# Decoder layer with attention, state-space mixer and gated convolutional feed-forward

A Trainium2 kernel in Tile, and a series of changes to it. Each change is traced through the code, then its result is given.

The kernel streams 384 weight units of `[P, UE]` through `Weights`: a DMA fills `raw`, ScalarE rounds it to `hi`, VectorE forms `lo`, and TensorE multiplies the split weights by split activations into PSUM. The mixer computes state-space and attention heads into `mT`; the output projection, a residual and a norm produce `xt` and `h2`; the gated convolutional feed-forward follows. At `deepen` a second pool adds weight slots, and `place` alternates units between the two pools. `rows_staggered` finishes token block 0 before block 1, and `cols_held` keeps eight weight units so that the feed-forward starts on block 0 while block 1 is still being normalised. The framework orders accesses from tracked dependencies and slot releases, and `tc.issue_after` adds placement edges on one engine.

## The inputs

The reference program's inputs, by name, type and shape:

~~~text
x: float32 [1, 256, 2048]
rel_bias: float32 [32, 8]
ln_mix_pre: float32 [1, 2048]
w_in: float32 [1, 2048, 5648]
ssm_conv_w: float32 [1, 4, 1536]
ssm_conv_b: float32 [1, 1536]
dt_bias: float32 [1, 16]
a_log: float32 [1, 16]
d_skip: float32 [1, 16]
ssm_norm_w: float32 [1, 1024]
w_out: float32 [1, 2048, 2048]
ln_mix_post: float32 [1, 2048]
ln_ffn_pre: float32 [1, 2048]
w_ffn_up: float32 [1, 2048, 11264]
ffn_conv_w: float32 [1, 3, 11264]
ffn_conv_b: float32 [1, 11264]
w_ffn_down: float32 [1, 5632, 2048]
ln_ffn_post: float32 [1, 2048]
~~~

## The kernel

This version passes the check below.

~~~python
from contextlib import ExitStack, nullcontext
import numpy as np
import concourse.bass as bass
import concourse.tile as tile
from concourse import mybir
from concourse._compat import with_exitstack
F32 = mybir.dt.float32
F32R = mybir.dt.float32r
I32 = mybir.dt.int32
BF16 = mybir.dt.bfloat16
AF = mybir.ActivationFunctionType
ALU = mybir.AluOpType
AX = mybir.AxisListType
PSUM = bass.MemoryType.PSUM
DRAM = bass.MemoryType.DRAM
P = 128
D = 2048
S = 256
NT = S // P
KT = D // P
H = 8
SH = 16
SG = 2
FF = 5632
NF = FF // P
HALF = NF // 2
EPS = 1e-6
NEG = -1e30
QSCALE = 128.0 ** -0.5
UE = 1024
RELW = 384
RAWB = 4
SPLB = 4
HOLD = 7
MORE = {"raw": 1, "whi": 4, "wlo": 3}
WARM = 16
PIECES = [(0, 256, 0), (1664, 2048, 1), (256, 640, 0), (640, 1152, 0), (1152, 1664, 0)]
V_MIXPOST, V_FFNPRE, V_FFNPOST, V_HEADS = 0, D, 2 * D, 3 * D
def f32(ap):
    return ap.bitcast(F32)
class Weights:
    def __init__(self, nc, pool, units):
        self.nc, self.pool, self.units = nc, pool, units
        self.fetched, self.ready, self.more, self.base, self.behind = 0, [], None, 0, 0
    def deepen(self, pool):
        self.more, self.base, self.behind = pool, self.fetched, 3
    def split(self, raw, hi, lo, i, s):
        nc = self.nc
        nc.sync.dma_start(out=raw[:, s], in_=self.units[i][:, s])
        nc.scalar.copy(hi[:, s], raw[:, s])
        nc.vector.tensor_tensor(lo[:, s], raw[:, s], f32(hi[:, s]), op=ALU.subtract)
    def place(self, i, n, bufs, dtype):
        pool = self.pool
        if self.more and (i - self.base) % (bufs + MORE[n]) < MORE[n]:
            pool, bufs = self.more, MORE[n]
        return pool.tile([P, UE], dtype, name=n, tag=n, bufs=bufs)
    def tiles(self, i):
        raw = self.place(i, "raw", RAWB, F32)
        hi, lo = (self.place(i, n, SPLB, F32R) for n in ("whi", "wlo"))
        self.ready.append((hi, lo))
        return raw, hi, lo, i
    def begin(self, n):
        self.fetched = n
        return [self.tiles(i) for i in range(n)]
    def fetch(self):
        if self.fetched < len(self.units):
            i = self.fetched
            self.fetched += 1
            self.split(*self.tiles(i), slice(0, UE))
    def tick(self):
        self.fetch()
        if self.behind:
            self.behind -= 1
            self.fetch()
    def take(self):
        while not self.ready:
            self.fetch()
        return self.ready.pop(0)
@with_exitstack
def decoder_layer(ctx, tc, x, xT, win, wdt, wout, wup, wdown, relb, vec, cols, mconv, fconv,
                  consts, onehot, out):
    nc = tc.nc
    ctx.enter_context(nc.allow_non_contiguous_dma(reason="overlapping rows of the bias table"))
    pers = ctx.enter_context(tc.tile_pool(name="pers", bufs=1))
    wp = ctx.enter_context(tc.tile_pool(name="wp", bufs=1))
    acc = ctx.enter_context(tc.tile_pool(name="acc", bufs=4, space=PSUM))
    msc = ctx.enter_context(tc.tile_pool(name="msc", bufs=4, space=PSUM))
    aux = nc.gpsimd.dma_start
    def row_bcast(off, n):
        return bass.AP(tensor=vec.tensor, offset=vec.offset + off, ap=[[0, P], [1, n]])
    def psum(name):
        return msc.tile([P, 512], F32, name=name, tag="m")
    def tok(t):
        return slice(t * P, (t + 1) * P)
    def chunk(c):
        return slice(c * 512, (c + 1) * 512)
    def rsqrt(a, meanwhile=None):
        w = a.shape[-1]
        y, q, r = (pers.tile([P, w], F32, name="rs" + n, tag=f"rs{n}{w}", bufs=4) for n in "yqr")
        nc.gpsimd.tensor_tensor(y, a, mhalf[:, :w], op=ALU.pow)
        if meanwhile:
            meanwhile()
        if w == 1:
            nc.vector.scalar_tensor_tensor(q, y, a, y, op0=ALU.mult, op1=ALU.mult)
        else:
            nc.vector.tensor_tensor(q, y, y, op=ALU.mult)
            nc.vector.tensor_tensor(q, q, a, op=ALU.mult)
        nc.vector.tensor_scalar(q, q, -0.5, 1.5, op0=ALU.mult, op1=ALU.add)
        nc.vector.tensor_tensor(r, y, q, op=ALU.mult)
        return r
    def mean_rsqrt(src, inv):
        w = src.shape[-1]
        a = pers.tile([P, w], F32, name="rsa", tag=f"rsa{w}", bufs=4)
        nc.vector.tensor_scalar(a, src, inv, EPS, op0=ALU.mult, op1=ALU.add)
        return rsqrt(a)
    def early_sum(parts):
        a, b = (pers.tile([P, 1], F32, name="es" + n, tag="es" + n, bufs=2) for n in "ab")
        nc.vector.tensor_reduce(a, parts, axis=AX.X, op=ALU.add)
        nc.vector.tensor_scalar(b, a, 1.0 / D, EPS, op0=ALU.mult, op1=ALU.add)
        return b
    def late_rsqrt(part, early, meanwhile):
        a = pers.tile([P, 1], F32, name="rsa", tag="rsa1", bufs=4)
        nc.vector.tensor_scalar(a, part, 1.0 / D, early, op0=ALU.mult, op1=ALU.add)
        return rsqrt(a, meanwhile)
    def along_tokens(dst, rs):
        ps = psum("prb")
        for t in range(NT):
            nc.tensor.transpose(ps[:, tok(t)], rs[t].to_broadcast([P, P]), ident)
        nc.scalar.copy(dst, ps[:, :S])
    junk = pers.tile([P, 512], F32, name="junk")
    def square_sum(dst, src):
        nc.scalar.activation(junk, src, AF.Square, accum_out=dst)
    def split_evac(dst, k, ts, ps):
        hi, lo = dst[:, k, 0, ts], dst[:, k, 1, ts]
        return (nc.scalar.copy(hi, ps).ins,
                nc.vector.tensor_tensor(lo, ps, f32(hi), op=ALU.subtract).ins)
    def split_scaled(dst, k, ts, src, w):
        hi, lo = dst[:, k, 0, ts], dst[:, k, 1, ts]
        nc.scalar.activation(hi, src, AF.Copy, scale=w)
        nc.vector.scalar_tensor_tensor(lo, src, w, f32(hi), op0=ALU.mult, op1=ALU.subtract)
    def cols_part(ps, w, aT, k, j):
        s = tok(j)
        nc.tensor.matmul(ps, w[0][:, s], aT[:, k, :, :], start=(k == 0), stop=False)
        end[0] = nc.tensor.matmul(ps[:, :S], w[1][:, s], aT[:, k, 0, :], start=False,
                                  stop=(k == KT - 1)).ins
    def cols_tok(ps, w, aT, k, j, t):
        s = tok(j)
        both = ps.rearrange("p (b c) -> p b c", b=2)[:, :, tok(t)]
        end[0] = nc.tensor.matmul(both, w[0][:, s], aT[:, k, :, tok(t)],
                                  start=(t == 0 and k == 0), stop=False).ins
        if t == NT - 1:
            end[0] = nc.tensor.matmul(ps[:, :S], w[1][:, s], aT[:, k, 0, :], start=False,
                                      stop=(k == KT - 1)).ins
        return end[0]
    def cols_sum(dst, ps):
        nc.scalar.copy(dst, ps[:, S:])
        nc.vector.tensor_tensor(dst, ps[:, :S], dst, op=ALU.add)
    pending, end = [], [None]
    def defer(units, fn, *args):
        pending.append([units, fn, args])
    def tick():
        ws.tick()
        for p in pending:
            p[0] -= 1
        due = [p for p in pending if p[0] <= 0]
        pending[:] = [p for p in pending if p[0] > 0]
        for _, fn, args in due:
            with tc.issue_after(end[0]):
                fn(*args)
    def cols_tile(ps, aT):
        for u in range(2):
            w = ws.take()
            for j in range(8):
                cols_part(ps, w, aT, u * 8 + j, j)
            tick()
    def cols_first(pss, aT, after):
        for k in range(KT):
            w = ws.take()
            for i, ps in enumerate(pss):
                cols_part(ps, w, aT, k, i)
            tick()
            after(k)
    def cols_held(pss, aT):
        w = []
        def first():
            w.extend(ws.take() for _ in range(2 * len(pss)))
            for k in range(KT):
                for i, ps in enumerate(pss):
                    yield cols_tok(ps, w[k // 8 * len(pss) + i], aT, k, k % 8, 0)
        def second(q):
            for i, ps in enumerate(pss):
                for k in range(q * 4, q * 4 + 4):
                    cols_tok(ps, w[k // 8 * len(pss) + i], aT, k, k % 8, 1)
                if q % 2:
                    tick()
        return first, second
    def col_psum():
        return acc.tile([P, 512], F32, name="pa", tag="a")
    def chunk_psums():
        return [acc.tile([P, 512], F32, name="pa", tag="a") for _ in range(NT)]
    def rows_part(ps, w, aT, k0, t, first, last):
        for j in range(2):
            s = chunk(j)
            a, b = aT[:, k0 + j, 0, tok(t)], aT[:, k0 + j, 1, tok(t)]
            nc.tensor.matmul(ps, a, w[0][:, s], start=(first and j == 0), stop=False)
            nc.tensor.matmul(ps, a, w[1][:, s], start=False, stop=False)
            end[0] = nc.tensor.matmul(ps, b, w[0][:, s], start=False,
                                      stop=(last and j == 1)).ins
    def rows_chunk(pss, aT, kts, first=True, last=True, done=None):
        n = len(kts)
        for i in range(n):
            w = ws.take()
            for t in range(NT):
                rows_part(pss[t], w, aT, kts[i], t, first and i == 0, last and i == n - 1)
            tick()
        if done:
            for t in range(NT):
                done(t, pss[t])
    def rows_staggered(pss, aT, kts, done, late, first=True):
        n = len(kts) - HOLD
        for i in range(n):
            w = ws.take()
            for t in range(NT):
                rows_part(pss[t], w, aT, kts[i], t, first and i == 0, False)
            tick()
        tail = [ws.take() for _ in range(HOLD)]
        for t in range(NT):
            for j in range(HOLD):
                rows_part(pss[t], tail[j], aT, kts[n + j], t, first and n + j == 0, j == HOLD - 1)
                if t == 1:
                    tick()
                    if j in late:
                        late[j]()
            done(t, pss[t])
    ws = Weights(nc, wp, [win[i] for i in range(win.shape[0])]
                 + [wout[i] for i in range(wout.shape[0])]
                 + [w for half in range(2)
                    for w in [wup[half * 88 + i] for i in range(88)]
                    + [wdown[half * 44 + i] for i in range(44)]])
    cstt = pers.tile([P, 2 * P + SH], F32, name="cst")
    ident, tri = (cstt[:, i * P:(i + 1) * P] for i in range(2))
    fold = cstt[:2 * SH, 2 * P:]
    ones = tri[:, P - 1:P]
    cw = pers.tile([P, 40], F32, name="cw")
    lnm, lnf, nw = cw[:, :KT], cw[:, KT:2 * KT], cw[:, 2 * KT:]
    mhalf = pers.tile([P, 2], F32, name="mhalf")
    nc.vector.memset(mhalf, -0.5)
    warm = pers.tile([P, 2], F32, name="warm")
    nc.scalar.activation(warm, mhalf, AF.Exp)
    rbc = pers.tile([P, S], F32, name="rbc", tag="rbc", bufs=1)
    zero = pers.tile([P, S], BF16, name="zero")
    nc.vector.memset(zero, 0.0)
    idle = psum("idle")
    for _ in range(WARM):
        nc.tensor.matmul(idle[:, :S], zero[:, :P], zero, start=True, stop=True)
    hT = pers.tile([P, KT, 2, S], F32R, name="hT", tag="h", bufs=1)
    with ExitStack() as mctx:
        mx = mctx.enter_context(tc.tile_pool(name="mx", bufs=1))
        mT = mx.tile([P, KT, 2, S], F32R, name="mT")
        with ExitStack() as actx:
            ax = actx.enter_context(tc.tile_pool(name="ax", bufs=1))
            dr = actx.enter_context(tc.tile_pool(name="dr", bufs=1, space=DRAM))
            xr = pers.tile([P, KT, S], F32, name="xr", tag="mm", bufs=1)
            nc.scalar.dma_start(out=cw, in_=cols)
            def load_x(g, n):
                nc.sync.dma_start(out=xr[:, g:g + n, :], in_=xT[:, g:g + n, :])
                for k in range(g, g + n):
                    split_scaled(hT, k, slice(0, S), xr[:, k, :], lnm[:, k:k + 1])
            wdr = ax.tile([P, KT, SH], F32, name="wdr")
            wd = ax.tile([P, KT, 2 * SH], F32R, name="wd")
            hv = ax.tile([P, 3, SH], F32, name="hv")
            mch = ax.tile([P, 12, 5], F32, name="mch")
            rb = ax.tile([33, H], F32, name="rb")
            oh = ax.tile([33, RELW], F32, name="oh", tag="rel", bufs=1)
            xsq = pers.tile([P, NT, D], F32, name="xsq", tag="xt", bufs=1)
            ssx = ax.tile([P, NT], F32, name="ssx")
            def load_small():
                nc.sync.dma_start(out=wdr, in_=wdt)
                nc.scalar.copy(wd[:, :, :SH], wdr)
                nc.vector.tensor_tensor(wd[:, :, SH:], wdr, f32(wd[:, :, :SH]), op=ALU.subtract)
                for dst, src in ((hv, row_bcast(V_HEADS, 48)), (mch, mconv), (cstt, consts),
                                 (rb, relb), (oh, onehot)):
                    nc.sync.dma_start(out=dst, in_=src)
                nc.vector.tensor_scalar(mch, mch, 0.5, None, op0=ALU.mult)
                nc.scalar.activation(aneg, hv[:, 1, :], AF.Exp)
                nc.vector.tensor_scalar(aneg, aneg, -1.0, None, op0=ALU.mult)
            def load_rows(t):
                nc.sync.dma_start(out=xsq[:, t, :], in_=x[0, tok(t), :])
                nc.scalar.activation(xsq[:, t, :], xsq[:, t, :], AF.Square,
                                     accum_out=ssx[:, t:t + 1])
            rr = ax.tile([P, NT], F32, name="rr")
            rh = ax.tile([P, NT], F32, name="rh")
            aneg = ax.tile([P, SH], F32, name="aneg")
            def token_rms():
                nc.vector.tensor_copy(rr, mean_rsqrt(ssx, 1.0 / D))
                nc.vector.tensor_scalar(rh, rr, 0.5, None, op0=ALU.mult)
            starts = ws.begin(4)
            load_x(0, 1)
            for c in range(2):
                ws.split(*starts[0], chunk(c))
            load_x(1, 1)
            ws.split(*starts[1], slice(0, UE))
            load_x(2, 2)
            for u in range(2, 4):
                ws.split(*starts[u], slice(0, UE))
            load_x(4, 2)
            def after(k):
                if k % 2 == 0 and k < 10:
                    load_x(6 + k, 2)
                elif k == 5:
                    load_small()
                elif k in (7, 9):
                    load_rows((k - 7) // 2)
                elif k == 13:
                    token_rms()
            pab = [psum("pab") for _ in range(4)] + [col_psum() for _ in range(4)]
            cols_first(pab, hT, after)
            pd = psum("pd")[:2 * SH, :S]
            for k in range(KT):
                nc.tensor.matmul(pd, wd[:, k, :], hT[:, k, 0, :], start=(k == 0), stop=False)
                nc.tensor.matmul(pd, wd[:, k, :], hT[:, k, 1, :], start=False,
                                 stop=(k == KT - 1))
            dsb = ax.tile([2 * SH, S], F32, name="dsb")
            nc.scalar.copy(dsb, pd)
            def small(name):
                return ax.tile([P, NT, SH], F32, name=name)
            dts, adt, acs, nacs = (small(n) for n in ("dts", "adt", "acs", "nacs"))
            dec, eacs = (ax.tile([P, SH], F32, name=n) for n in ("dec", "eacs"))
            rows = pers.tile([P, NT, SG, 8, P], F32, name="rows", tag="mm", bufs=1)
            acsT = ax.tile([2 * SH, NT, P], F32R, name="acsT")
            foldr = ax.tile([2 * SH, SH], F32R, name="foldr")
            def time_steps():
                e, s1, s2, q1, dxr = (small(n) for n in ("de", "ds", "dss", "dq", "dxr"))
                pdt = psum("pdt").rearrange("p (i c) -> p i c", c=SH)
                for t in range(NT):
                    nc.tensor.matmul(pdt[:, t, :], dsb[:, tok(t)], fold, start=True, stop=True)
                for t in range(NT):
                    nc.vector.scalar_tensor_tensor(dxr[:, t, :], pdt[:, t, :], rr[:, t:t + 1],
                                                   hv[:, 0, :], op0=ALU.mult, op1=ALU.add)
                nc.vector.scalar_tensor_tensor(e, dxr, -1.0, dxr, op0=ALU.mult, op1=ALU.min)
                nc.scalar.activation(e, e, AF.Exp)
                nc.vector.tensor_scalar(s1, e, 2.0, None, op0=ALU.add)
                nc.vector.reciprocal(s1, s1)
                nc.vector.tensor_tensor(s1, s1, e, op=ALU.mult)
                nc.vector.tensor_tensor(s2, s1, s1, op=ALU.mult)
                nc.vector.tensor_scalar(q1, s2, 2.0 / 17, 2.0 / 15, op0=ALU.mult, op1=ALU.add)
                for c in (13, 11, 9, 7, 5, 3, 1):
                    nc.vector.tensor_tensor(q1, q1, s2, op=ALU.mult)
                    nc.vector.tensor_scalar(q1, q1, 2.0 / c, None, op0=ALU.add)
                nc.vector.tensor_tensor(q1, q1, s1, op=ALU.mult)
                nc.vector.scalar_tensor_tensor(dts, dxr, 0.0, q1, op0=ALU.max, op1=ALU.add)
                nc.vector.tensor_tensor(adt, dts, aneg[:, None, :].to_broadcast([P, NT, SH]),
                                        op=ALU.mult)
            def decays():
                pc = psum("pc").rearrange("p (i c) -> p i c", c=SH)
                for t in range(NT):
                    nc.tensor.matmul(pc[:, t, :], tri, adt[:, t, :], start=True, stop=True)
                nc.tensor.matmul(pc[:, 2, :], ones.to_broadcast([P, P]), adt[:, 0, :], start=True,
                                 stop=True)
                nc.vector.tensor_copy(acs, pc[:, :NT, :])
                nc.vector.tensor_scalar(nacs, acs, -1.0, None, op0=ALU.mult)
                nc.vector.tensor_tensor(dec, pc[:, 2, :], acs[:, 0, :], op=ALU.subtract)
                nc.scalar.activation(dec, dec, AF.Exp)
                nc.scalar.activation(eacs, acs[:, 1, :], AF.Exp)
            def decay_rows():
                both = ax.tile([P, NT, 2, SH], F32R, name="both")
                hi, lo = both[:, :, 0, :], both[:, :, 1, :]
                nc.vector.tensor_copy(hi, acs)
                nc.vector.tensor_tensor(lo, acs, f32(hi), op=ALU.subtract)
                nc.vector.tensor_copy(foldr, fold)
                pat = psum("pat")
                for t in range(NT):
                    nc.tensor.transpose(pat[:2 * SH, tok(t)],
                                        f32(both[:, t, :, :].rearrange("p i h -> p (i h)")), ident)
                nc.vector.tensor_copy(acsT.rearrange("p t c -> p (t c)"), pat[:2 * SH, :S])
            def conv_mix(f, u, dst):
                wv = mch[:, f, :]
                c, th = (ax.tile([P, S], F32, name="cm" + n, tag="cv", bufs=5) for n in "ct")
                nc.vector.tensor_tensor(u, u, rbc, op=ALU.mult)
                nc.scalar.activation(c, u, AF.Identity, scale=wv[:, 3:4], bias=wv[:, 4:5])
                for sh in (1, 2, 3):
                    nc.vector.scalar_tensor_tensor(c[:, sh:], u[:, :S - sh], wv[:, 3 - sh:4 - sh],
                                                   c[:, sh:], op0=ALU.mult, op1=ALU.add)
                nc.scalar.activation(th, c, AF.Tanh)
                nc.vector.scalar_tensor_tensor(dst, th, 1.0, c, op0=ALU.add, op1=ALU.mult)
            bc = ax.tile([P, 4, S], F32, name="bc")
            xs = [ax.tile([P, 1024], F32, name=f"xs{t}") for t in range(NT)]
            btok = ax.tile([P, SG, P], F32, name="btok")
            cbT = ax.tile([P, NT, SG, P], F32, name="cbT")
            def b_and_c():
                pbt = psum("pbt").rearrange("p (g c) -> p g c", c=P)
                for g in range(SG):
                    nc.tensor.transpose(pbt[:, g, :], bc[:, g, :P], ident)
                nc.scalar.copy(btok, pbt[:, :SG, :])
                pcb = psum("pcb").rearrange("p (t g c) -> p t g c", t=NT, g=SG)
                for t in range(NT):
                    for g in range(SG):
                        nc.tensor.matmul(pcb[:, t, g, :], bc[:, g, tok(t)],
                                         bc[:, 2 + g, tok(t)], start=True, stop=True)
                mask = tri[:, None, None, :].to_broadcast([P, NT, SG, P])
                nc.vector.tensor_tensor(cbT, pcb, mask, op=ALU.mult)
            def x_tokens(f, xsT):
                px = psum("px")
                for t in range(NT):
                    nc.tensor.transpose(px[:, tok(t)], xsT[:, tok(t)], ident)
                for t in range(NT):
                    nc.scalar.copy(xs[t][:, tok(f)], px[:, tok(t)])
            def bias_rows():
                pr = psum("pr")
                nc.tensor.matmul(pr[:H, :RELW], rb, oh, start=True, stop=True)
                rv = ax.tile([H, RELW], F32, name="rv", tag="rel", bufs=1)
                nc.vector.tensor_copy(rv, pr[:H, :RELW])
                rd = dr.tile([H, RELW], F32, name="rd")
                aux(out=rd, in_=rv)
                aux(out=bias, in_=bass.AP(tensor=rd.tensor, offset=rd.offset,
                                          ap=[[1, P], [RELW, H], [1, S]]))
            bv = pers.tile([P, 2, D], F32, name="bv", tag="xt", bufs=1)
            bias = bv[:, 0, :].rearrange("p (h c) -> p h c", h=H)
            v = bv[:, 1, :].rearrange("p (t c) -> p t c", t=NT)
            def per_head(ap):
                return ap[:, :, None].to_broadcast([P, 8, 64])
            def heads(ap):
                return ap.rearrange("p (h d) -> p h d", d=64)
            prev = ax.tile([P, SG, 512], F32, name="prev")
            xcs = {}
            def ssd_decay(h):
                g, i = divmod(h, 8)
                pr = psum("pdr").rearrange("p (h t c) -> p h t c", h=2, t=NT)
                for k in range(2):
                    nc.tensor.matmul(pr[:, k].rearrange("p t c -> p (t c)"),
                                     foldr[:, h + k:h + k + 1].to_broadcast([2 * SH, P]),
                                     acsT.rearrange("p t c -> p (t c)"), start=True, stop=True)
                for k in range(2):
                    for t in range(NT):
                        nc.vector.tensor_scalar(rows[:, t, g, i + k, :], pr[:, k, t, :],
                                                nacs[:, t, h + k:h + k + 1], 0.0, op0=ALU.add,
                                                op1=ALU.min)
                for t in range(NT):
                    seg = rows[:, t, g, i:i + 2, :]
                    nc.scalar.activation(seg, seg, AF.Exp)
                defer(1, ssd_mask, g, i)
            def ssd_mask(g, i):
                for t in range(NT):
                    seg = rows[:, t, g, i:i + 2, :]
                    nc.vector.tensor_tensor(seg, seg,
                                            cbT[:, t, g, :][:, None, :].to_broadcast([P, 2, P]),
                                            op=ALU.mult)
            def ssd_inputs(t, g):
                hs = slice(g * 8, g * 8 + 8)
                xg = xs[t][:, chunk(g)]
                xc = ax.tile([P, 512], F32, name="xc", tag="xc", bufs=4)
                nc.vector.tensor_tensor(heads(xc), heads(xg), per_head(dts[:, t, hs]), op=ALU.mult)
                nc.vector.tensor_tensor(heads(xg), heads(xg), per_head(hv[:, 2, hs]), op=ALU.mult)
                xcs[t, g] = xc
                if t == 0:
                    xd = ax.tile([P, 512], F32, name="xd", tag="xc", bufs=4)
                    nc.vector.tensor_tensor(heads(xd), heads(xc), per_head(dec[:, hs]),
                                            op=ALU.mult)
                    xcs[g] = xd
            def ssd_diag(t, g):
                xg = xs[t][:, chunk(g)]
                py = psum("py")
                for i in range(8):
                    nc.tensor.matmul(py[:, i * 64:(i + 1) * 64], rows[:, t, g, i, :],
                                     xcs[t, g][:, i * 64:(i + 1) * 64], start=True, stop=True)
                nc.vector.tensor_tensor(xg, xg, py, op=ALU.add)
                if t == 0:
                    pst = psum("pst")
                    nc.tensor.matmul(pst, btok[:, g, :], xcs[g], start=True, stop=True)
                    nc.scalar.copy(prev[:, g, :], pst)
            def ssd_off(g):
                xg = xs[1][:, chunk(g)]
                po = psum("po")
                nc.tensor.matmul(po, bc[:, 2 + g, tok(1)], prev[:, g, :], start=True, stop=True)
                yo = ax.tile([P, 512], F32, name="yo", tag="xc", bufs=4)
                nc.vector.tensor_tensor(heads(yo), heads(po),
                                        per_head(eacs[:, g * 8:g * 8 + 8]), op=ALU.mult)
                nc.vector.tensor_tensor(xg, xg, yo, op=ALU.add)
            xsTs = [ax.tile([P, S], F32, name="xsT", tag="xsT", bufs=4) for _ in range(4)]
            for i in range(4):
                cols_sum(bc[:, i, :], pab[i])
            for i in range(4):
                cols_sum(xsTs[i], pab[4 + i])
            defer(1, along_tokens, rbc, [rr[:, t:t + 1] for t in range(NT)])
            defer(1, time_steps)
            defer(2, decays)
            for i in range(4):
                defer(3 + i, conv_mix, 8 + i, bc[:, i, :], bc[:, i, :])
            defer(8, b_and_c)
            defer(9, decay_rows)
            for f in range(4):
                defer(7 + 2 * f, conv_mix, f, xsTs[f], xsTs[f])
                defer(11 + 2 * f, x_tokens, f, xsTs[f])
            defer(14, bias_rows)
            for h in range(0, SH, 2):
                defer(15 + h, ssd_decay, h)
            for t in range(NT):
                defer(18 + t, ssd_inputs, t, 0)
            defer(24, ssd_diag, 0, 0)
            defer(26, ssd_diag, 1, 0)
            defer(27, ssd_off, 0)
            def v_out(c):
                def fn(t, ps):
                    nc.scalar.activation(v[:, t, chunk(c)], ps, AF.Copy, scale=rr[:, t:t + 1])
                return fn
            for c in range(2):
                rows_chunk(chunk_psums(), hT, range(0, KT, 2), done=v_out(c))
            for f in range(4, 8):
                pa = col_psum()
                cols_tile(pa, hT)
                xsT = ax.tile([P, S], F32, name="xsT", tag="xsT", bufs=4)
                cols_sum(xsT, pa)
                conv_mix(f, xsT, xsT)
                defer(4, x_tokens, f, xsT)
            for t in range(NT):
                defer(5 + t, ssd_inputs, t, 1)
            defer(10, ssd_diag, 0, 1)
            defer(12, ssd_diag, 1, 1)
            defer(13, ssd_off, 1)
            def gate(c):
                def fn(t, ps):
                    sz = ax.tile([P, 512], F32, name="sz", tag="sz", bufs=2)
                    nc.scalar.activation(sz, ps, AF.Tanh, scale=rh[:, t:t + 1])
                    nc.vector.scalar_tensor_tensor(sz, sz, 1.0, ps, op0=ALU.add, op1=ALU.mult)
                    gate_norm(c, t, sz)
                return fn
            def gate_norm(c, t, sz):
                y = xs[t][:, chunk(c)]
                nc.vector.scalar_tensor_tensor(y, sz, rh[:, t:t + 1], y, op0=ALU.mult,
                                               op1=ALU.mult)
                sg = ax.tile([P, 1], F32, name="sg", tag="sg", bufs=2)
                square_sum(sg, y)
                rg = mean_rsqrt(sg, 1.0 / 512)
                nc.vector.tensor_scalar(y, y, rg, None, op0=ALU.mult)
                defer(3, gate_out, c, t)
            def gate_out(c, t):
                y = xs[t][:, chunk(c)]
                pt = psum("pyt").rearrange("p (j c) -> p j c", c=P)
                for j in range(4):
                    nc.tensor.transpose(pt[:, j, :], y[:, tok(j)], ident)
                for j in range(4):
                    k = c * 4 + j
                    split_scaled(mT, 8 + k, tok(t), pt[:, j, :], nw[:, k:k + 1])
            def logits(h, qT, kT):
                lg = psum("lg")
                nc.tensor.matmul(lg[:, :S], qT[:, :P], kT, start=True, stop=True)
                nc.tensor.matmul(lg[:, S:S + P], qT[:, P:], kT[:, tok(0)], start=True, stop=True)
                pm = ax.tile([P, 3 * P], F32, name="pm", tag="pm", bufs=3)
                parts = (slice(0, S), slice(S, S + P))
                nc.vector.tensor_tensor(pm[:, :S], lg[:, :S], bias[:, h, :], op=ALU.add)
                nc.vector.tensor_tensor(pm[:, S:], lg[:, S:S + P], bias[:, h, P:], op=ALU.add)
                st = ax.tile([P, 4], F32, name="st", tag="st", bufs=2)
                for i, p in enumerate(parts):
                    nc.vector.tensor_reduce(st[:, i:i + 1], pm[:, p], axis=AX.X, op=ALU.max)
                nc.vector.tensor_scalar(st[:, :2], st[:, :2], -1.0, None, op0=ALU.mult)
                for i, p in enumerate(parts):
                    nc.scalar.activation(pm[:, p], pm[:, p], AF.Exp, bias=st[:, i:i + 1],
                                         accum_out=st[:, 2 + i:3 + i])
                nc.vector.reciprocal(st[:, 2:], st[:, 2:])
                for i, p in enumerate(parts):
                    nc.vector.tensor_scalar(pm[:, p], pm[:, p], st[:, 2 + i:3 + i], None,
                                            op0=ALU.mult)
                defer(3, transposed, h, pm)
            def transposed(h, pm):
                pt = psum("ppt")
                for j, i in enumerate((0, 2, 1)):
                    nc.tensor.transpose(pt[:, tok(j)], pm[:, tok(i)], ident)
                pT = ax.tile([P, 3 * P], F32, name="pT", tag="pm", bufs=3)
                nc.scalar.copy(pT, pt[:, :3 * P])
                defer(1, values, h, pT)
            def values(h, pT):
                po = psum("pav")
                nc.tensor.matmul(po[:, :S], v[:, 0, tok(h)], pT[:, :S], start=True, stop=False)
                nc.tensor.matmul(po[:, :P], v[:, 1, tok(h)], pT[:, S:], start=False, stop=True)
                split_evac(mT, h, slice(0, S), po[:, S - 1::-1])
            def head(h):
                pq = col_psum()
                cols_tile(pq, hT)
                qT, kT = (ax.tile([P, S], F32, name=n, tag="qk", bufs=4) for n in ("qT", "kT"))
                cols_sum(kT, pq)
                nc.vector.scalar_tensor_tensor(qT, kT[:, ::-1], QSCALE, rbc[:, ::-1],
                                               op0=ALU.mult, op1=ALU.mult)
                pk = col_psum()
                cols_tile(pk, hT)
                cols_sum(kT, pk)
                nc.vector.tensor_tensor(kT, kT, rbc, op=ALU.mult)
                defer(2, logits, h, qT, kT)
            for h in range(2):
                head(h)
            for c in range(2):
                rows_chunk(chunk_psums(), hT, range(0, KT, 2), done=gate(c))
            for h in range(2, H):
                head(h)
            lo, hi = range(8, KT, 2), range(0, 8, 2)
            first = [chunk_psums() for _ in range(2)]
            for c in range(2):
                rows_chunk(first[c], mT, lo, last=False)
            assert not pending
        mm = pers.tile([P, NT, D], F32, name="mm", tag="mm", bufs=1)
        xt = pers.tile([P, NT, D], F32, name="xt", tag="xt", bufs=1)
        for t in range(NT):
            aux(out=xt[:, t, :], in_=x[0, tok(t), :])
        ws.deepen(ctx.enter_context(tc.tile_pool(name="wq", bufs=1, side="right")))
        px = mctx.enter_context(tc.tile_pool(name="px", bufs=1))
        wpost = px.tile([P, D], F32, name="wpost")
        aux(out=wpost, in_=row_bcast(V_MIXPOST, D))
        lnrow = px.tile([P, D], F32, name="lnrow")
        aux(out=lnrow, in_=row_bcast(V_FFNPRE, D))
        ss = [[pers.tile([P, 4], F32, name=f"ss{n}{t}") for t in range(NT)] for n in range(3)]
        ss1 = pers.tile([P, NT, 4], F32, name="ss1")
        h2 = pers.tile([P, KT, 2, S], F32R, name="h2", tag="h", bufs=1)
        def post(c):
            def fn(t, ps):
                square_sum(ss[0][t][:, c:c + 1], ps)
                nc.vector.tensor_tensor(mm[:, t, chunk(c)], ps, wpost[:, chunk(c)], op=ALU.mult)
            return fn
        def last_post(t, ps):
            square_sum(ss[0][t][:, 3:4], ps)
            last = mm[:, t, chunk(3)]
            r = late_rsqrt(ss[0][t][:, 3:4], early[t], lambda: nc.vector.tensor_tensor(
                last, ps, wpost[:, chunk(3)], op=ALU.mult))
            for q in range(4):
                x1 = xt[:, t, chunk(q)]
                nc.vector.scalar_tensor_tensor(x1, mm[:, t, chunk(q)], r, x1, op0=ALU.mult,
                                               op1=ALU.add)
                nc.vector.tensor_tensor(hls[t][q], x1, lnrow[:, chunk(q)], op=ALU.mult)
        def hl_tiles():
            return [px.tile([P, 512], F32, name="hl", tag="hl", bufs=4) for _ in range(4)]
        def features(t, q, since=None):
            pt = psum("pxt").rearrange("p (j c) -> p j c", c=P)
            with ahead(since):
                for j in range(4):
                    nc.tensor.transpose(pt[:, j, :], hls[t][q][:, tok(j)], ident)
                return split_evac(h2, slice(q * 4, q * 4 + 4), tok(t), pt)
        def ahead(since):
            if since is None:
                return nullcontext()
            return tc.high_priority(offset=tc.cur_priority - since)
        def second_rms():
            for t in range(NT):
                for q in range(4):
                    square_sum(ss1[:, t, q:q + 1], xt[:, t, chunk(q)])
            a = pers.tile([P, NT], F32, name="sum1")
            nc.vector.tensor_reduce(a, ss1, axis=AX.X, op=ALU.add)
            return mean_rsqrt(a, 1.0 / D)
        hls = [hl_tiles()]
        for c in range(2):
            rows_chunk(first[c], mT, hi, first=False, done=post(c))
        both = list(lo) + list(hi)
        rows_chunk(chunk_psums(), mT, both, done=post(2))
        early = [early_sum(ss[0][t][:, :3]) for t in range(NT)]
        since = []
        def done(t, ps):
            if t == 0:
                last_post(t, ps)
                since.append(tc.cur_priority)
        begun = [col_psum() for _ in range(2)]
        pss = chunk_psums()
        rows_staggered(pss, mT, both, done, {HOLD - 4 + q: lambda q=q: features(0, q) for q in range(4)})
        begun += [psum("pq") for _ in range(2)]
        held_first, held_second = cols_held(begun, h2)
        marks = list(held_first())
        hls.append(hl_tiles())
        with ahead(since[0]):
            last_post(1, pss[1])
        for q, mark in ((0, marks[48]), (1, marks[63])):
            with tc.issue_after(mark):
                features(1, q, since[0])
        for q in range(4):
            held_second(q)
            if q < 2:
                with tc.issue_after(end[0]):
                    came = features(1, q + 2, since[0])
        with tc.issue_after(came[0]), tc.issue_after(came[1]):
            sums = second_rms()
    fp = ctx.enter_context(tc.tile_pool(name="fp", bufs=1))
    fcv = fp.tile([P, 2 * NF, 4], F32, name="fcv")
    aux(out=fcv, in_=fconv)
    gT = fp.tile([P, HALF, 2, S], F32R, name="gT")
    fa = pers.tile([P, NT, D], F32, name="fa", tag="mm", bufs=1)
    rb2 = pers.tile([P, S], F32, name="rb2", tag="rbc", bufs=1)
    def conv_ffn(f, ps):
        wv = fcv[:, f, :]
        u, c = (fp.tile([P, S], F32, name="cf" + n, tag="cf", bufs=8) for n in "uc")
        cols_sum(u, ps)
        nc.vector.tensor_tensor(u, u, rb2, op=ALU.mult)
        nc.scalar.activation(c, u, AF.Identity, scale=wv[:, 2:3], bias=wv[:, 3:4])
        for sh in (1, 2):
            nc.vector.scalar_tensor_tensor(c[:, sh:], u[:, :S - sh], wv[:, 2 - sh:3 - sh],
                                           c[:, sh:], op0=ALU.mult, op1=ALU.add)
        return c
    fearly = []
    def fdone(half, c):
        def fn(t, ps):
            f = fa[:, t, chunk(c)]
            if half == 0:
                nc.scalar.copy(f, ps)
                return
            m = ps
            if c < 2:
                nc.vector.tensor_tensor(f, ps, f, op=ALU.add)
                m = f
            square_sum(ss[2][t][:, c:c + 1], m)
            def scale():
                nc.vector.tensor_tensor(f, m, wpo[:, chunk(c)], op=ALU.mult)
            if c < 3:
                scale()
                return
            r = late_rsqrt(ss[2][t][:, 3:4], fearly[t], scale)
            for i, (q, e, eng) in enumerate(PIECES):
                o, x1 = fa[:, t, q:e], xt[:, t, q:e]
                if eng:
                    nc.scalar.activation(o, o, AF.Copy, scale=r)
                    nc.gpsimd.tensor_tensor(x1, x1, o, op=ALU.add)
                else:
                    nc.vector.scalar_tensor_tensor(x1, o, r, x1, op0=ALU.mult, op1=ALU.add)
                (nc.sync if i % 2 else nc.scalar).dma_start(out=out[0, tok(t), q:e], in_=x1)
        return fn
    def gated(i, pg, pu):
        cg = conv_ffn(i, pg)
        nc.scalar.activation(cg, cg, AF.Gelu_apprx_tanh)
        cu = conv_ffn(NF + i, pu)
        k = i % HALF
        nc.vector.tensor_tensor(cu, cg, cu, op=ALU.mult)
        split_evac(gT, k, slice(0, S), cu)
    held = []
    for half in range(2):
        if half == 0:
            along_tokens(rb2, [sums[:, t:t + 1] for t in range(NT)])
            for i in range(2):
                defer(1 + 2 * i, gated, i, *begun[2 * i:2 * i + 2])
        for i in range(max(2, half * HALF), (half + 1) * HALF):
            pg, pu = col_psum(), col_psum()
            cols_tile(pg, h2)
            cols_tile(pu, h2)
            gated(i, pg, pu)
        if half == 1:
            wpo = pers.tile([P, D], F32, name="wpo", tag="h", bufs=1)
            aux(out=wpo, in_=row_bcast(V_FFNPOST, D))
        for c in range(4):
            if half == 0 and c >= 2:
                held.append([psum("ph") for _ in range(NT)])
                rows_chunk(held[-1], gT, range(0, HALF, 2), last=False)
            elif half == 1 and c == 2:
                rows_chunk(held[0], gT, range(0, HALF, 2), first=False, done=fdone(1, c))
            elif half == 1 and c == 3:
                fearly += [early_sum(ss[2][t][:, :3]) for t in range(NT)]
                rows_staggered(held[1], gT, range(0, HALF, 2), fdone(1, 3), {}, first=False)
            else:
                rows_chunk(chunk_psums(), gT, range(0, HALF, 2), done=fdone(half, c))
def _cols_units(w):
    k, n = w.shape
    a = w.reshape(k // 1024, 8, P, n // P, P)
    return np.ascontiguousarray(a.transpose(3, 0, 2, 1, 4)).reshape(-1, P, UE)
def _rows_units(w):
    k, n = w.shape
    a = w.reshape(k // 256, 2, P, n // 512, 512)
    return np.ascontiguousarray(a.transpose(3, 0, 2, 1, 4)).reshape(n // 512, k // 256, P, UE)
def _one_hot():
    n = np.arange(256)
    nf = np.maximum(n, 1).astype(np.float32)
    large = 16 + (np.log(nf / np.float32(16)) / np.float32(np.log(8.0)) * np.float32(16)).astype(np.int32)
    bucket = np.where(n < 16, n, np.minimum(large, 31))
    oh = np.zeros((33, RELW), np.float32)
    for m in range(RELW):
        d = 255 - m
        oh[bucket[d] if d >= 0 else 32, m] = 1.0
    return oh
def _constants():
    i = np.arange(P)
    c = np.zeros((P, 2 * P + SH), np.float32)
    c[i, i] = 1.0
    c[:, P:2 * P] = i[:, None] <= i[None, :]
    j = np.arange(2 * SH)
    c[j, 2 * P + j % SH] = 1.0
    return c
def kernel(**inputs):
    import concourse.bacc as bacc
    from concourse.bass_utils import run_bass_kernel_spmd
    a = {n: np.asarray(v) for n, v in inputs.items()}
    w_in, w_out, w_up, w_down = (a[n][0] for n in ("w_in", "w_out", "w_ffn_up", "w_ffn_down"))
    def cols(w):
        return _cols_units(w)
    def rows(w):
        return _rows_units(w).reshape(-1, P, UE)
    q, k = (cols(w_in[:, o:o + 1024]).reshape(H, 2, P, UE) for o in (0, 1024))
    first = np.concatenate([w_in[:, 5120:5632], w_in[:, 4096:4608]], axis=1)
    qk = np.stack([q, k], axis=1).reshape(H, -1, P, UE)
    win = np.concatenate([first.reshape(KT, P, UE), rows(w_in[:, 2048:3072]),
                          cols(w_in[:, 4608:5120]), qk[:2].reshape(-1, P, UE),
                          rows(w_in[:, 3072:4096]), qk[2:].reshape(-1, P, UE)])
    wdt = np.ascontiguousarray(w_in[:, 5632:].reshape(KT, P, SH).transpose(1, 0, 2))
    o = _rows_units(w_out)
    ssm, att = [4, 5, 6, 7], [0, 1, 2, 3]
    wout = np.concatenate([o[0, ssm], o[1, ssm], o[0, att], o[1, att],
                           o[2, ssm + att], o[3, ssm + att]])
    up = cols(w_up).reshape(2, NF, 2, P, UE)
    wup = np.ascontiguousarray(up.transpose(1, 0, 2, 3, 4)).reshape(-1, P, UE)
    wup[:8] = wup[[0, 2, 4, 6, 1, 3, 5, 7]]
    d = _rows_units(w_down).reshape(4, 2, HALF // 2, P, UE)
    wdown = np.ascontiguousarray(d.transpose(1, 0, 2, 3, 4)).reshape(-1, P, UE)
    def taps(w, b):
        t = np.concatenate([w[0], b], axis=0)
        return np.ascontiguousarray(t.reshape(t.shape[0], -1, P).transpose(2, 1, 0))
    f4 = np.float32
    arrays = {
        "x": a["x"],
        "xT": np.ascontiguousarray(a["x"][0].reshape(S, KT, P).transpose(2, 1, 0)),
        "win": win,
        "wdt": wdt,
        "wout": wout,
        "wup": wup,
        "wdown": wdown,
        "relb": np.concatenate([a["rel_bias"], np.full((1, H), NEG, f4)]),
        "vec": np.concatenate([a[n].reshape(-1) for n in
                               ("ln_mix_post", "ln_ffn_pre", "ln_ffn_post", "dt_bias", "a_log", "d_skip")]),
        "cols": np.concatenate([a[n].reshape(-1, P).T for n in
                                ("ln_mix_pre", "ln_ffn_pre", "ssm_norm_w")], axis=1),
        "mconv": taps(a["ssm_conv_w"], a["ssm_conv_b"]),
        "fconv": taps(a["ffn_conv_w"], a["ffn_conv_b"]),
        "consts": _constants(),
        "onehot": _one_hot(),
    }
    nc = bacc.Bacc("TRN2", target_bir_lowering=False, num_devices=1)
    args, feed = [], {}
    for name, arr in arrays.items():
        arr = np.ascontiguousarray(arr)
        feed[f"in_{name}_dram"] = arr
        args.append(nc.dram_tensor(f"in_{name}_dram", arr.shape, mybir.dt.from_np(arr.dtype),
                                   kind="ExternalInput").ap())
    args.append(nc.dram_tensor("out_0_dram", (1, S, D), F32, kind="ExternalOutput").ap())
    with tile.TileContext(nc) as tc:
        decoder_layer(tc, *args)
    r = run_bass_kernel_spmd(nc, [feed], core_ids=[0])
    return r.results[0]["out_0_dram"]
~~~

## The check

Each version is built for the chip and then run in the instruction-level simulator with its race detector on. The run must end, and the outputs must be finite and agree with the reference within bounds. A version can fail by a data race (a PSUM bank conflict among them), a semaphore race, a deadlock, NaN or inf, wrong values, a read of memory that it has not written, or a refusal by the build. The simulator fills memory that was never written with NaN and refuses most reads of bytes that still belong to an earlier tile. Tile gives a tile its slot at its first write; tiles of one tag take their slots in the order in which the code first writes them, while other ready work may be reordered; a deadlock over slots is found when the kernel is built.

## Change 1, to the kernel above

~~~diff
--- before.py
+++ after.py
@@ -132,8 +132,8 @@
         nc.scalar.activation(junk, src, AF.Square, accum_out=dst)
     def split_evac(dst, k, ts, ps):
         hi, lo = dst[:, k, 0, ts], dst[:, k, 1, ts]
-        return (nc.scalar.copy(hi, ps).ins,
-                nc.vector.tensor_tensor(lo, ps, f32(hi), op=ALU.subtract).ins)
+        nc.scalar.copy(hi, ps)
+        nc.vector.tensor_tensor(lo, ps, f32(hi), op=ALU.subtract)
     def split_scaled(dst, k, ts, src, w):
         hi, lo = dst[:, k, 0, ts], dst[:, k, 1, ts]
         nc.scalar.activation(hi, src, AF.Copy, scale=w)
@@ -631,7 +631,7 @@
             with ahead(since):
                 for j in range(4):
                     nc.tensor.transpose(pt[:, j, :], hls[t][q][:, tok(j)], ident)
-                return split_evac(h2, slice(q * 4, q * 4 + 4), tok(t), pt)
+                split_evac(h2, slice(q * 4, q * 4 + 4), tok(t), pt)
         def ahead(since):
             if since is None:
                 return nullcontext()
@@ -670,9 +670,8 @@
             held_second(q)
             if q < 2:
                 with tc.issue_after(end[0]):
-                    came = features(1, q + 2, since[0])
-        with tc.issue_after(came[0]), tc.issue_after(came[1]):
-            sums = second_rms()
+                    features(1, q + 2, since[0])
+        sums = second_rms()
     fp = ctx.enter_context(tc.tile_pool(name="fp", bufs=1))
     fcv = fp.tile([P, 2 * NF, 4], F32, name="fcv")
     aux(out=fcv, in_=fconv)
~~~

The change removes the `issue_after` edges that placed `second_rms` behind the last `features` evacuations, and `split_evac` and `features` no longer return instructions. Two things are to be checked: whether `second_rms` still reads `xt` only after both `last_post` calls have written it, and whether its `junk` writes and `sums` stay correctly ordered wherever the scheduler places them.

`second_rms` reads `xt[:, t, chunk(q)]` for both `t`. The last writers traced before it are the `x1` updates in `last_post(0, ps)` and `last_post(1, pss[1])`, so all eight squares carry a tracked dependency on them. The later writers of `xt`, in `fdone`, are traced afterwards and wait for these reads. The removed edges ran to the `split_evac` instructions, which touch `pt` and `h2`, never `xt`.

`junk` is a single tile that `square_sum` only writes; no line reads it, and all its writers are ScalarE activations. The results go to eight separate columns of `ss1`, which `tensor_reduce` reads whole. `sum1`, `ss1` and the width-2 `rsqrt` tiles lie in `pers`; that width is used twice, against four slots per tag. `along_tokens(rb2, ...)` reads `sums` through a dependency.

Dropping the placement edges adds no wait, and the tiles that `second_rms` allocates are all in `pers`. The returns have no reader left: `values` and `gated` ignore `split_evac`'s value, and the marks come from `cols_tok`, which still returns `end[0]`.

Verdict: it passes the check.

Result: the version passed the check.

## Change 2, on top of change 1

~~~diff
--- before.py
+++ after.py
@@ -1,4 +1,4 @@
-from contextlib import ExitStack, nullcontext
+from contextlib import ExitStack
 import numpy as np
 import concourse.bass as bass
 import concourse.tile as tile
@@ -623,19 +623,14 @@
                 x1 = xt[:, t, chunk(q)]
                 nc.vector.scalar_tensor_tensor(x1, mm[:, t, chunk(q)], r, x1, op0=ALU.mult,
                                                op1=ALU.add)
-                nc.vector.tensor_tensor(hls[t][q], x1, lnrow[:, chunk(q)], op=ALU.mult)
-        def hl_tiles():
-            return [px.tile([P, 512], F32, name="hl", tag="hl", bufs=4) for _ in range(4)]
-        def features(t, q, since=None):
+                hl = px.tile([P, 512], F32, name="hl", tag="hl", bufs=4)
+                nc.vector.tensor_tensor(hl, x1, lnrow[:, chunk(q)], op=ALU.mult)
+                hls.append(hl)
+        def features(t, q):
             pt = psum("pxt").rearrange("p (j c) -> p j c", c=P)
-            with ahead(since):
-                for j in range(4):
-                    nc.tensor.transpose(pt[:, j, :], hls[t][q][:, tok(j)], ident)
-                split_evac(h2, slice(q * 4, q * 4 + 4), tok(t), pt)
-        def ahead(since):
-            if since is None:
-                return nullcontext()
-            return tc.high_priority(offset=tc.cur_priority - since)
+            for j in range(4):
+                nc.tensor.transpose(pt[:, j, :], hls[t * 4 + q][:, tok(j)], ident)
+            split_evac(h2, slice(q * 4, q * 4 + 4), tok(t), pt)
         def second_rms():
             for t in range(NT):
                 for q in range(4):
@@ -643,34 +638,32 @@
             a = pers.tile([P, NT], F32, name="sum1")
             nc.vector.tensor_reduce(a, ss1, axis=AX.X, op=ALU.add)
             return mean_rsqrt(a, 1.0 / D)
-        hls = [hl_tiles()]
+        hls = []
         for c in range(2):
             rows_chunk(first[c], mT, hi, first=False, done=post(c))
         both = list(lo) + list(hi)
         rows_chunk(chunk_psums(), mT, both, done=post(2))
         early = [early_sum(ss[0][t][:, :3]) for t in range(NT)]
-        since = []
         def done(t, ps):
             if t == 0:
                 last_post(t, ps)
-                since.append(tc.cur_priority)
         begun = [col_psum() for _ in range(2)]
         pss = chunk_psums()
         rows_staggered(pss, mT, both, done, {HOLD - 4 + q: lambda q=q: features(0, q) for q in range(4)})
         begun += [psum("pq") for _ in range(2)]
         held_first, held_second = cols_held(begun, h2)
         marks = list(held_first())
-        hls.append(hl_tiles())
-        with ahead(since[0]):
+        with tc.high_priority():
             last_post(1, pss[1])
-        for q, mark in ((0, marks[48]), (1, marks[63])):
-            with tc.issue_after(mark):
-                features(1, q, since[0])
+            for q, mark in ((0, marks[48]), (1, marks[63])):
+                with tc.issue_after(mark):
+                    features(1, q)
         for q in range(4):
             held_second(q)
             if q < 2:
-                with tc.issue_after(end[0]):
-                    features(1, q + 2, since[0])
+                with tc.high_priority():
+                    with tc.issue_after(end[0]):
+                        features(1, q + 2)
         sums = second_rms()
     fp = ctx.enter_context(tc.tile_pool(name="fp", bufs=1))
     fcv = fp.tile([P, 2 * NF, 4], F32, name="fcv")
~~~

The change allocates each `hl` tile inside `last_post`, indexes `hls` as a flat list, and replaces the `ahead(since)` offsets with plain `tc.high_priority()`. Two things are to be checked: whether the four `hl` slots are released by `features(0, q)` before `last_post(1, pss[1])` needs them, and whether the `pxt` and `pq` tiles of tag `m` can obtain slots in code order.

`done(0, ps)` runs after the `t == 0` steps and appends `hls[0]` to `hls[3]`; the late calls fire at `t == 1`, steps 3 to 6, so `hls[t * 4 + q]` exists for each. The four `hl` slots are then full. `features(0, q)` alone reads `hls[q]`, and its transposes need no product of the `t == 1` steps. `last_post(1, pss[1])` appends entries 4 to 7 and writes each after a release. Plain `tc.high_priority()` only ranks ready work, so the lower-ranked `features(0, q)` still runs when `hl` has no free slot.

Tag `m` has four slots. From the late calls on, the code writes four `pxt`, then two `pq`, then `pxt` for `features(1, 0)` to `features(1, 3)`. Each `pxt` is released by its `split_evac`; the two `pq` stay until the deferred `gated`, leaving two slots for the later `pxt` and `prb`.

`features(1, 1)` follows `marks[63]`, which reads unit 127. Units 120 to 127 give `whi` residues 4 to 7 and 0 to 3 modulo 8, so all eight have slots.

Verdict: it passes the check.

Result: the version passed the check.

## Change 3, on top of change 1

~~~diff
--- before.py
+++ after.py
@@ -43,7 +43,7 @@
         self.nc, self.pool, self.units = nc, pool, units
         self.fetched, self.ready, self.more, self.base, self.behind = 0, [], None, 0, 0
     def deepen(self, pool):
-        self.more, self.base, self.behind = pool, self.fetched, 3
+        self.more, self.base, self.behind = pool, self.fetched, MORE["whi"]
     def split(self, raw, hi, lo, i, s):
         nc = self.nc
         nc.sync.dma_start(out=raw[:, s], in_=self.units[i][:, s])
~~~

The change makes `deepen` set `behind` to `MORE["whi"]`, which is four, so that four ticks rather than three fetch a second unit. Two things are to be checked: whether the `wlo` slots can serve the deeper prefetch without a wait that closes a cycle, and whether the units taken by `rows_staggered` and `cols_held` still match the fetch order and find `whi` slots.

`wlo` has 4 + 3 slots, so unit `i` needs the slot of unit `i - 7`. With eight units ahead, the `lo` of 108 is fetched when 101 are taken and waits for unit 101 to be multiplied. That product needs unit 101's own pair, its activations and its open PSUM banks, and no later unit. A waiting `lo` keeps its `raw`, and a `raw` waits for the subtraction five units earlier; every such wait points at a lower number, so none closes a circle.

Before `rows_staggered` 112 units are taken and 120 fetched; its first step makes that 113 and 121. The seven tail takes leave unit 120 in `ready`, and the seven ticks at `t == 1` add 121 to 127, so `cols_held` pops its eight in order. Their `whi` residues modulo 8 are 4 to 7 and 0 to 3: eight different slots, last held by 112 to 119, whose readers all precede `held_first`.

The `lo` of 127 waits for unit 120, last read in `held_second(1)`, and is first read in `held_second(2)`.

Verdict: it passes the check.

Result: the version passed the check.
